# A change to a kernel

A Trainium2 kernel in Tile. Each change is traced through the code before it is run; then its result is given, and at the end why.

## The inputs

From the reference program:

~~~python
D_MODEL = 1024
BATCH = 1
SEQ = 2048
DEPTH = 1
HEAD_DIM = 64
A_HEADS = 6
A_WIDTH = A_HEADS * HEAD_DIM
GMLP_CHUNK = 128
POOL_WINDOWS = (2, 4, 8, 16)
B_GROUPS = len(POOL_WINDOWS)
B_GROUP_DIM = 64
B_WIDTH = B_GROUPS * B_GROUP_DIM
DILATED_CONFIGS = ((128, 1), (512, 4), (2048, 16))
C_HEADS_PER_GROUP = 2
C_GROUPS = len(DILATED_CONFIGS)
C_HEADS = C_GROUPS * C_HEADS_PER_GROUP
C_WIDTH = C_HEADS * HEAD_DIM
C_OUT_WIDTH = C_HEADS_PER_GROUP * HEAD_DIM
MIX_WIDTH = A_WIDTH + B_WIDTH + C_WIDTH
IN_WIDTH = 2 * A_WIDTH + B_WIDTH + 3 * C_WIDTH
OUT_WIDTH = A_WIDTH + B_WIDTH + C_OUT_WIDTH
N_BUCKETS = 32
MAX_DISTANCE = 1024
MEM_LEN = 256
X_HEADS = 4
X_HEAD_DIM = D_MODEL // X_HEADS
D_FF = 128 * ((8 * D_MODEL // 3 + 127) // 128)
CONV_WIDTH = 3
EPS = 1e-6
NEG_INF = -1e30
kernel_name = "hybrid_gmlp_pool_dilated_encoder"
~~~

The reference program's inputs, by name, type and shape:

~~~text
x: float32 [1, 2048, 1024]
mem: float32 [1, 256, 1024]
rel_table: float32 [32, 6]
mem_norm_g: float32 [1024]
norm_mix_g: float32 [1, 1024]
w_in: float32 [1, 1024, 2176]
b_in: float32 [1, 2176]
gmlp_v_g: float32 [1, 6, 64]
gmlp_w_s: float32 [1, 6, 128, 128]
gmlp_b_s: float32 [1, 6, 128]
pool_w: float32 [1, 4, 64, 64]
pool_b: float32 [1, 4, 64]
pool_scale: float32 [1, 256]
w_out: float32 [1, 768, 1024]
b_out: float32 [1, 1024]
norm_mem_g: float32 [1, 1024]
xattn_w_q: float32 [1, 1024, 1024]
xattn_w_kv: float32 [1, 1024, 2048]
xattn_w_o: float32 [1, 1024, 1024]
xattn_b_o: float32 [1, 1024]
norm_ffn_g: float32 [1, 1024]
ffn_w_up: float32 [1, 1024, 5632]
ffn_b_up: float32 [1, 5632]
ffn_conv_w: float32 [1, 3, 5632]
ffn_conv_b: float32 [1, 5632]
ffn_w_down: float32 [1, 2816, 1024]
ffn_b_down: float32 [1, 1024]
final_norm_g: float32 [1024]
~~~

## The kernel

This version passes the check below. Parts that the changes do not touch are left out, as marked.

~~~python
import math
from contextlib import ExitStack
import numpy as np
import concourse.bass as bass
import concourse.tile as tile
from concourse import mybir
from concourse.masks import make_identity
F32 = mybir.dt.float32
F32R = mybir.dt.float32r
I32 = mybir.dt.int32
AF = mybir.ActivationFunctionType
ALU = mybir.AluOpType
AX = mybir.AxisListType
PSUM = bass.MemoryType.PSUM
DRAM = bass.MemoryType.DRAM
P = 128
S = 2048
D = 1024
KD = D // P
NS = S // P
FF = 2816
NF = FF // P
EPS = 1e-6
class Ctx:
# ... lines 25 to 29 left out
    def rsqrt(self, pool, ss, n, width, tag):
        nc = self.nc
        v = pool.tile([P, n], F32, name="rs_v", tag="rs_v" + tag)
        y = pool.tile([P, n], F32, name="rs_y", tag="rs_y" + tag)
        c = pool.tile([P, n], F32, name="rs_c", tag="rs_c" + tag)
        nc.vector.tensor_scalar(v, ss, 1.0 / width, EPS, op0=ALU.mult, op1=ALU.add)
        nc.vector.tensor_scalar(y.bitcast(I32), v.bitcast(I32), 1, None, op0=ALU.arith_shift_right)
        nc.vector.tensor_scalar(y.bitcast(I32), y.bitcast(I32), -1, 0x5F3759DF, op0=ALU.mult, op1=ALU.add)
        for _ in range(3):
            nc.vector.tensor_tensor(c, y, y, op=ALU.mult)
            nc.vector.scalar_tensor_tensor(c, c, -0.5, v, op0=ALU.mult, op1=ALU.mult)
            nc.vector.scalar_tensor_tensor(y, c, 1.5, y, op0=ALU.add, op1=ALU.mult)
        return y
    def split_w(self, pool, src, hi_tag, name, n, hi_eng="pool", lo_eng="dve"):
        nc = self.nc
        hi = pool.tile([P, n], F32R, name=name + "h", tag=hi_tag + "h")
        lo = pool.tile([P, n], F32R, name=name + "l", tag=hi_tag + "l")
        if hi_eng == "pool":
            nc.gpsimd.tensor_scalar(hi, src, 1.0, 1.0, op0=ALU.mult, op1=ALU.mult)
        else:
            nc.scalar.activation(hi, src, AF.Copy)
        eng = nc.vector if lo_eng == "dve" else nc.gpsimd
        eng.tensor_tensor(lo, src, hi.bitcast(F32), op=ALU.subtract)
        return hi, lo
    def mm3(self, out, a, b, start, stop):
        mm = self.nc.tensor.matmul
        mm(out, a[0], b[0], start=start, stop=False)
        mm(out, a[0], b[1], start=False, stop=False)
        mm(out, a[1], b[0], start=False, stop=stop)
    def norm_rows(self, xts, sq, small, width, tag):
        nc = self.nc
        n = len(xts)
        ss = small.tile([P, n], F32, name="ss", tag="ss" + tag)
        for j, xt in enumerate(xts):
            nc.scalar.activation(sq(), xt, AF.Square, accum_out=ss[:, j:j + 1])
        r = self.rsqrt(small, ss, n, width, tag)
        for j, xt in enumerate(xts):
            nc.gpsimd.tensor_scalar(xt, xt, r[:, j:j + 1], 1.0, op0=ALU.mult, op1=ALU.mult)
    def transpose_split(self, xts, widths, g, psum, ptag, hi, lo):
        nc = self.nc
        tot = sum(widths)
        for k in range(KD):
            pt = psum.tile([P, 512], F32, name="pt", tag=ptag)
            for j, xt in enumerate(xts):
                nc.tensor.transpose(pt[:, j * P:(j + 1) * P], xt[:, k * P:(k + 1) * P], self.ident)
            nc.scalar.activation(hi[:, k, :tot], pt[:, :tot], AF.Copy, scale=g[:, k:k + 1])
            nc.vector.scalar_tensor_tensor(lo[:, k, :tot], pt[:, :tot], g[:, k:k + 1],
                                           hi[:, k, :tot].bitcast(F32), op0=ALU.mult, op1=ALU.subtract)
def ffn(cx, x2, w_up, b_up, conv, w_down, b_down, gn, g_fin, out):
    tc, nc = cx.tc, cx.nc
    H = S // 2
# ... lines 81 to 97 stand in the diff
        gk = one.tile([P, KD], F32, name="gk")
# ... lines 99 to 109 stand in the diff
                xt = stp.tile([P, D], F32, name="st", tag="st")
                nc.sync.dma_start(xt, x2[s * P:(s + 1) * P])
                xts.append(xt)
            m = len(xts)
            ss = sm.tile([P, 2, 4], F32, name="ss", tag="ss")
            for j, xt in enumerate(xts):
                for i in range(2):
                    nc.scalar.activation(tp.tile([P, 512], F32, name="sq", tag="t"), xt[:, i * 512:(i + 1) * 512],
                                         AF.Square, accum_out=ss[:, i, j:j + 1])
            st_ = sm.tile([P, 4], F32, name="st_", tag="st_")
            nc.vector.tensor_tensor(st_[:, :m], ss[:, 0, :m], ss[:, 1, :m], op=ALU.add)
# ... lines 121 to 131 stand in the diff
                nc.scalar.activation(hi[:, k, :n], sl, AF.Copy, scale=gk[:, k:k + 1])
                nc.vector.scalar_tensor_tensor(lo[:, k, :n], sl, gk[:, k:k + 1], hi[:, k, :n].bitcast(F32),
                                               op0=ALU.mult, op1=ALU.subtract)
            return hi, lo
        def up_tile(half, f, hts):
            wh, wl = load_w(wup, "wu", w_up[f])
            u = up.tile([P, H + 4], F32, name="u", tag="u")
            if half == 0:
                nc.gpsimd.memset(u[:, 0:1], 0.0)
            else:
                nc.gpsimd.tensor_copy(u[:, 0:3], carry[:, f, 0:3])
                nc.gpsimd.memset(u[:, H + 1:H + 2], 0.0)
            pos = 1 if half == 0 else 3
            for (c0, n), (hh, hl) in zip(cols[half], hts):
                pu = psu.tile([P, 512], F32, name="pu", tag="pu")
                for k in range(KD):
                    a = (wh[:, k * P:(k + 1) * P], wl[:, k * P:(k + 1) * P])
                    cx.mm3(pu[:, :n], a, (hh[:, k, :n], hl[:, k, :n]), k == 0, k == KD - 1)
                nc.scalar.activation(u[:, pos:pos + n], pu[:, :n], AF.Identity, bias=vec[:, 0, f:f + 1])
                pos += n
            if half == 0:
# ... lines 153 to 163 left out
        def act_tile(half, f, hts):
            gt = up_tile(half, f, hts)
            for t in gt:
                nc.scalar.activation(t, t, AF.Silu)
            vt = up_tile(half, f + NF, hts)
            ah = actp.tile([P, H], F32R, name="ah", tag="ah")
            al = actp.tile([P, H], F32R, name="al", tag="al")
            for i in range(2):
                sl = slice(i * 512, (i + 1) * 512)
                nc.vector.tensor_tensor(gt[i], gt[i], vt[i], op=ALU.mult)
                nc.scalar.activation(ah[:, sl], gt[i], AF.Copy)
                nc.vector.tensor_tensor(al[:, sl], gt[i], ah[:, sl].bitcast(F32), op=ALU.subtract)
            return ah, al
        def down(acc, acts, wds):
            for s in range(8):
                for d in range(2):
                    pd = psd.tile([P, 512], F32, name="pd", tag="pd")
                    for i, (a, w) in enumerate(zip(acts, wds)):
                        sl = slice(s * P, (s + 1) * P)
                        dl = slice(d * 512, (d + 1) * 512)
# ... lines 184 to 211 stand in the diff
                                         AF.Square, accum_out=ss[:, i:i + 1])
                nc.vector.tensor_tensor(ss[:, 2:3], ss[:, 0:1], ss[:, 1:2], op=ALU.add)
# ... lines 214 to 220 stand in the diff
    with ExitStack() as es:
        pool = lambda name, bufs, **k: es.enter_context(tc.tile_pool(name=name, bufs=bufs, **k))
        one = pool("a_one", 1)
        hp = pool("a_h", 2)
# ... lines 225 to 268 stand in the diff
            for k in range(KD):
                sl = slice(k * P, (k + 1) * P)
                cx.mm3(pz, (wh[:, sl], wl[:, sl]), (ht[0][:, k], ht[1][:, k]), k == 0, k == KD - 1)
            z = evp.tile([P, 512], F32, name="zt", tag="zt")
            nc.scalar.activation(z, pz, AF.Identity, bias=bt[:, b:b + 1])
            nc.scalar.dma_start(zt[b, :, c * 512:(c + 1) * 512], z)
        def za(c, ht):
            u = vp.tile([P, 4, AH, 64], F32, name="u", tag="u")
            v = vp.tile([P, 4, AH, 64], F32, name="v", tag="v")
            for j in range(4):
                for i, t in ((1, v), (0, u)):
                    pz = ps.tile([P, 512], F32, name="pz", tag="pz")
                    for k in range(KD):
                        sl = slice(j * P, (j + 1) * P)
                        cx.mm3(pz[:, :AW], (ht[0][:, k, sl], ht[1][:, k, sl]),
                               tuple(w[:, k % 2, :] for w in wa[i][k // 2]), k == 0, k == KD - 1)
                    tj = t[:, j].rearrange("p h e -> p (h e)")
                    nc.vector.tensor_tensor(tj, pz[:, :AW], ba[:, i * AW:(i + 1) * AW], op=ALU.add)
                    nc.scalar.activation(tj, tj, AF.Gelu_apprx_tanh)
            sq = vp.tile([P, 4, AH, 64], F32, name="vsq", tag="vl")
            nc.gpsimd.tensor_tensor(sq, v, v, op=ALU.mult)
            ss = sm.tile([P, 4, AH], F32, name="vss", tag="vss")
# ... lines 291 to 293 left out
            nc.vector.tensor_tensor(v, v, r4.unsqueeze(3).to_broadcast([P, 4, AH, 64]), op=ALU.mult)
            nc.gpsimd.tensor_tensor(v, v, vg.rearrange("p (h e) -> p h e", h=AH).unsqueeze(1)
                                    .to_broadcast([P, 4, AH, 64]), op=ALU.mult)
            vh = vp.tile([P, 4, AH, 64], F32R, name="vh", tag="vh")
            vl = vp.tile([P, 4, AH, 64], F32R, name="vl", tag="vl")
            nc.scalar.activation(vh, v, AF.Copy)
            nc.vector.tensor_tensor(vl, v, vh.bitcast(F32), op=ALU.subtract)
            return u, vh, vl
        def gate(c, u, vh, vl):
            for h in range(AH):
                pg = pst.tile([P, 512], F32, name="pt", tag="pt")
                p4 = pg[:, :256].rearrange("p (n e) -> p n e", n=4)
                sl = slice(h * P, (h + 1) * P)
                cx.mm3(p4, (ws[0][:, sl], ws[1][:, sl]), (vh[:, :, h], vl[:, :, h]), True, True)
                nc.vector.scalar_tensor_tensor(u[:, :, h], p4, bs[:, h:h + 1], u[:, :, h], op0=ALU.add, op1=ALU.mult)
            for i in range(3):
                pt = pst.tile([P, 512], F32, name="pt", tag="pt")
                for j in range(4):
                    uj = u[:, j].rearrange("p h e -> p (h e)")
                    nc.tensor.transpose(pt[:, j * P:(j + 1) * P], uj[:, i * P:(i + 1) * P], cx.ident)
# ... lines 314 to 327 stand in the diff
        nc.sync.dma_start(vg, v_g.to_broadcast([P, AW]))
# ... lines 329 to 334 stand in the diff
            for b in range(11):
                t_block(c, b, ht)
                if b == 1 and c < 3:
# ... lines 338 to 369 stand in the diff
        pool = lambda name, bufs, **k: es.enter_context(tc.tile_pool(name=name, bufs=bufs, **k))
        one = pool("m_one", 1)
# ... lines 372 to 382 stand in the diff
        psp = pool("m_psp", 2, space=PSUM)
        pso = pool("m_pso", 2, space=PSUM)
        psk = pool("m_psk", 2, space=PSUM)
        BW = 2560
        og = {g: dr.tile([S, 132], F32, name=f"og{g}") for g in (1, 2)}
        def group(g):
            d = DIL[g]
            L = S // d
            pad = 0 if d == 16 else 64
            LP = L + 2 * pad
            nkt = 1 if d == 16 else 2
            W = nkt * P
            nt = LP // P
            nb = L // P
            def stage(b, pd, dup):
                t = big.tile([P, BW], F32, name="big", tag="big")
                n = (L + 2 * pd) * d
                if pd:
                    nc.gpsimd.memset(t[:, :pd * d], 0.0)
                    nc.gpsimd.memset(t[:, n - pd * d:n], 0.0)
# ... lines 403 to 408 left out
            q, kh, kl = [], [], []
            for a in range(2):
                s = stage(5 + g, pad, a)
                h = qk.tile([P, d, LP], F32R, name=f"kh{a}", tag=f"kh{a}")
                lo = qk.tile([P, d, LP], F32R, name=f"kl{a}", tag=f"kl{a}")
# ... lines 414 to 427 left out
            for i0 in range(0, n, 4):
# ... lines 429 to 433 left out
                nc.scalar.activation(vh[:, i0:i0 + m], pt[:, :m], AF.Copy)
                nc.vector.tensor_tensor(vl[:, i0:i0 + m], pt[:, :m], vh[:, i0:i0 + m].bitcast(F32), op=ALU.subtract)
            mid = qk.tile([P, 2, 256], F32, name="mid", tag="mid")
            for a in range(2):
                off = 192 - pad
                src = tt[g, a, off:off + P * (WB - 1)].rearrange("(q w) -> q w", w=WB - 1)
                nc.sync.dma_start(mid[:, a, :W], src[:, :W])
            masks = [mid, mid, mid]
            if pad:
                for i, sl in ((0, slice(0, 64)), (2, slice(192, 256))):
                    m = qk.tile([P, 2, 256], F32, name=f"mk{i}", tag=f"mk{i}")
                    nc.gpsimd.tensor_copy(m, mid)
                    nc.gpsimd.memset(m[:, :, sl], -1e30)
                    masks[i] = m
            def block(r, b, oe):
                mk = masks[0 if b == 0 else 2 if b == nb - 1 else 1]
                pl = psl.tile([P, 2, 256], F32, name="pl", tag="pl")
                qs = slice(b * P, (b + 1) * P)
                ks = slice(b * P, b * P + W)
# ... lines 453 to 465 stand in the diff
                    for t in range(nkt):
                        nc.tensor.transpose(pt[:, a * nkt + t], lg[:, a, t * P:(t + 1) * P], cx.ident)
                n2 = 2 * nkt
                ph = wk.tile([P, 4, P], F32R, name="ph", tag="ph")
                pl_ = wk.tile([P, 4, P], F32R, name="pl_", tag="pl_")
                nc.scalar.activation(ph[:, :n2], pt[:, :n2], AF.Copy)
                nc.vector.tensor_tensor(pl_[:, :n2], pt[:, :n2], ph[:, :n2].bitcast(F32), op=ALU.subtract)
                po = pso.tile([P, P], F32, name="po", tag="po")
                for a in range(2):
                    es_ = slice(a * 64, (a + 1) * 64)
                    for t in range(nkt):
                        i = a * nkt + t
                        vi = r * nt + b + t
                        cx.mm3(po[:, es_], (ph[:, i], pl_[:, i]), (vh[:, vi, es_], vl[:, vi, es_]),
                               t == 0, t == nkt - 1)
                nc.scalar.activation(oe[:, 0:128], po, AF.Copy)
            return block
        def attention():
            for g in (2, 1):
                blk = group(g)
                d = DIL[g]
                ogv = og[g].rearrange("(l d) c -> d l c", d=d)
                for r in range(d):
                    for b in range(S // d // P):
                        oe = ox.tile([P, 132], F32, name="oe", tag="oe", bufs=4)
                        blk(r, b, oe)
                        nc.scalar.dma_start(ogv[r, b * P:(b + 1) * P, :], oe)
            blk = group(0)
            for c in range(4):
                e = [ox.tile([P, 4, 132], F32, name=f"e{g}", tag=f"e{g}", bufs=2 if g == 0 else 1) for g in range(3)]
                for g in (1, 2):
                    nc.sync.dma_start(e[g], og[g][c * 512:(c + 1) * 512, :].rearrange("(n p) c -> p n c", p=P))
# ... lines 498 to 508 stand in the diff
                    nc.vector.tensor_tensor(wd[:, g], e[g][:, :, 130:132], dm[:, g], op=ALU.mult)
                nc.vector.tensor_tensor(wd[:, 0], wd[:, 0], wd[:, 1], op=ALU.add)
                nc.vector.tensor_tensor(wd[:, 0], wd[:, 0], wd[:, 2], op=ALU.add)
                nc.vector.reciprocal(wd[:, 1], wd[:, 0])
                for g in range(3):
                    nc.vector.tensor_tensor(dm[:, g], dm[:, g], wd[:, 1], op=ALU.mult)
                y = [t[:, :, :128].rearrange("p n (a e) -> p n a e", a=2) for t in e]
                for g in range(3):
                    eng = nc.gpsimd if g == 1 else nc.vector
                    eng.tensor_tensor(y[g], y[g], dm[:, g].unsqueeze(3).to_broadcast([P, 4, 2, 64]), op=ALU.mult)
                nc.vector.tensor_tensor(y[0], y[0], y[2], op=ALU.add)
                nc.vector.tensor_tensor(y[0], y[0], y[1], op=ALU.add)
                pt = psp.tile([P, 4, P], F32, name="pt", tag="pt")
                for j in range(4):
                    nc.tensor.transpose(pt[:, j], e[0][:, j, :128], cx.ident)
                yo = wk.tile([P, 512], F32, name="yo", tag="yo", bufs=1)
                nc.scalar.activation(yo, pt.rearrange("p a e -> p (a e)"), AF.Copy)
                nc.scalar.dma_start(yt[5, :, c * 512:(c + 1) * 512], yo)
        def pooling(i):
            bw = pp.tile([P, P], F32, name="bw", tag="bw")
# ... lines 529 to 531 left out
            wh, wl = cx.split_w(pp, bw, "pw", "pw", P)
# ... lines 533 to 538 left out
            for c in range(4):
# ... lines 540 to 550 left out
                for step in range(2 + 2 * i):
                    lo, hi = ((1, 0), (1, 1), (2, 2), (4, 4))[step]
                    v0, v1 = v0 + lo, v1 - hi
                    last = step == 1 + 2 * i
# ... lines 555 to 562 left out
                if c == 0:
                    nc.vector.tensor_tensor(sv[:, 0:8], sv[:, 0:8], vec[:, 4:12], op=ALU.mult)
                if c == 3:
                    nc.vector.tensor_tensor(sv[:, 504:], sv[:, 504:], vec[:, 12:20], op=ALU.mult)
                nc.vector.scalar_tensor_tensor(sv, sv, vec[:, 2:3], z[:, M:M + 512], op0=ALU.mult, op1=ALU.subtract)
                h, l = cx.split_w(pp, sv, "pzs", "pzs", 512)
                pt = psk.tile([P, 512], F32, name="pp", tag="pk")
                cx.mm3(pt, (wh, wl), (h, l), True, True)
                yo = wk.tile([P, 512], F32, name="yp", tag="ev", bufs=2)
                nc.vector.tensor_scalar(yo, pt, vec[:, 0:1], vec[:, 1:2], op0=ALU.add, op1=ALU.mult)
                nc.scalar.dma_start(yt[3 + i, :, c0:c0 + 512], yo)
        attention()
        pooling(0)
        pooling(1)
        def load_w(src):
            t = st.tile([P, D], F32, name="st", tag="st")
            nc.sync.dma_start(t, src)
            return cx.split_w(kwp, t, "kw", "kw", D)
        gk = one.tile([P, KD], F32, name="gk")
        nc.sync.dma_start(gk, gm)
# ... lines 583 to 595 stand in the diff
        ml = kvp.tile([P, KD, 256], F32R, name="ml")
        for k in range(KD):
            pt = psk.tile([P, 512], F32, name="pt", tag="pk")
            for j, mt in enumerate(mts):
                nc.tensor.transpose(pt[:, j * P:(j + 1) * P], mt[:, k * P:(k + 1) * P], cx.ident)
            nc.scalar.activation(mh[:, k], pt[:, :256], AF.Copy, scale=gk[:, k:k + 1])
# ... lines 602 to 618 stand in the diff
                        pt = psk.tile([P, 512], F32, name="pt", tag="pk")
# ... lines 620 to 628 stand in the diff
                                                 scale=gq[:, 2 * dp + j:2 * dp + j + 1])
                        nc.scalar.dma_start(a_d[2 * dp * P:(2 * dp + 2) * P, h * 256:(h + 1) * 256]
                                            .rearrange("(a p) m -> p a m", p=P), ev)
                else:
                    for mb in range(2):
# ... lines 634 to 643 stand in the diff
                            nc.scalar.activation(evf, pt, AF.Copy)
                            r0 = h * 256 + mb * P
                            nc.scalar.dma_start(vo_d[r0:r0 + P, hs], evf)
def shape_constants():
    dl = np.arange(WB) - 192
    onehot = np.zeros((3, 32, WB), np.float32)
    for g, d in enumerate(DIL):
        rel = dl * d
        ret = (rel > 0).astype(np.int32) * 16
        n = np.abs(rel)
        large = 8 + (np.log(np.maximum(n, 1) / 8) / math.log(1024 / 8) * 8).astype(np.int32)
        b = ret + np.where(n < 8, n, np.minimum(large, 15))
        onehot[g, b, np.arange(WB)] = (np.abs(dl) <= 64)
    mrow = np.where(np.abs(dl) <= 64, 0.0, -1e30).astype(np.float32)[None]
    edge = np.ones((P, 2, 16), np.float32)
    invw = np.ones((P, 2), np.float32)
    for gi, w in enumerate((2, 4, 8, 16)):
        pos = np.arange(S)
        cnt = np.clip(pos + w // 2, 0, S) - np.clip(pos - w // 2, 0, S)
        rows = slice((gi % 2) * 64, (gi % 2) * 64 + 64)
# ... lines 664 to 667 left out
def mix_out_xattn(cx, x, yt, w_out, b_out, a_d, vo_d, b_o, x1_d, x2_d):
    tc, nc = cx.tc, cx.nc
    with ExitStack() as es:
        pool = lambda name, bufs, **k: es.enter_context(tc.tile_pool(name=name, bufs=bufs, **k))
        res = pool("c_res", 1)
        st = pool("c_st", 2)
        sm = pool("c_s", 4)
        def load_w(pl, tag, src, **k):
            t = st.tile([P, D], F32, name="st", tag="st")
            nc.sync.dma_start(t, src)
            return cx.split_w(pl, t, tag, tag, D, **k)
        with ExitStack() as ea:
# ... lines 680 to 687 left out
            for s in range(NS):
                sl = slice(s * P, (s + 1) * P)
# ... lines 690 to 695 left out
                xt = yp.tile([P, D], F32, name="xt", tag="xt")
                nc.sync.dma_start(xt, x[sl])
                nc.gpsimd.tensor_tensor(xt, xt, bo, op=ALU.add)
                for h in range(2):
                    hs = slice(h * 512, (h + 1) * 512)
                    pt = ps.tile([P, 512], F32, name="pt", tag="pt")
# ... lines 702 to 710 left out
        xp = pool("c_x", 3)
        wk = pool("c_w", 2)
        ps = pool("c_ps", 2, space=PSUM)
        pst = pool("c_pst", 2, space=PSUM)
# ... lines 715 to 717 left out
        def evac(src, hi, lo, half):
            hs = slice(4 * half, 4 * half + 4)
# ... lines 720 to 723 left out
                pt = pst.tile([P, 4, P], F32, name="pt", tag="pt")
# ... lines 725 to 728 left out
        def head(s):
            sl = slice(s * P, (s + 1) * P)
            xt = xp.tile([P, D], F32, name="x1", tag="x1")
# ... lines 732 to 735 left out
            ss = sm.tile([P, 1], F32, name="ss", tag="ss")
# ... lines 737 to 740 left out
            pl = ps.tile([P, 4, 256], F32, name="pl", tag="pl")
            plf = pl.rearrange("p h m -> p (h m)")
            for h in range(2):
                hs = slice(h * 512, (h + 1) * 512)
                for k in range(KD):
                    cx.mm3(plf[:, hs], (hh[:, k], hl[:, k]), (am[k][0][:, hs], am[k][1][:, hs]), k == 0, k == KD - 1)
            mx = sm.tile([P, 4], F32, name="mx", tag="mx")
            for h in range(2):
                nc.vector.tensor_reduce(mx[:, 2 * h:2 * h + 2], pl[:, 2 * h:2 * h + 2], axis=AX.X, op=ALU.max)
            nm = sm.tile([P, 4], F32, name="nm", tag="nm")
            nc.vector.tensor_scalar(nm, mx, r, -1.0, op0=ALU.mult, op1=ALU.mult)
            dn = sm.tile([P, 4], F32, name="dn", tag="dn")
            for h in range(4):
                nc.scalar.activation(p[:, h], pl[:, h], AF.Exp, bias=nm[:, h:h + 1], scale=r,
                                     accum_out=dn[:, h:h + 1])
            rd = sm.tile([P, 4], F32, name="rd", tag="rd")
# ... lines 757 to 761 left out
        def tail(s, xt, p):
            sl = slice(s * P, (s + 1) * P)
# ... lines 764 to 766 left out
            for h in range(2):
                hs = slice(h * 512, (h + 1) * 512)
                po = psv.tile([P, 512], F32, name="po", tag="po")
                for k in range(KD):
                    cx.mm3(po, (ph[:, k], pl_[:, k]), (vm[k][0][:, hs], vm[k][1][:, hs]), k == 0, k == KD - 1)
                nc.vector.tensor_tensor(xt[:, hs], xt[:, hs], po, op=ALU.add)
            nc.scalar.dma_start(x2_d[sl], xt)
        prev = None
        for s in range(NS):
            cur = head(s)
            if prev:
                tail(s - 1, *prev)
            prev = cur
        tail(NS - 1, *prev)
def body(tc, x, gmix, w_t, b_t, w_a, b_a, v_g, w_s, b_s, rel, oh, mrow, pw, pb, psc, edge, invw, mem, gm, w_kv, w_qt,
         w_o, gmem, w_out, b_out, b_o, w_up, b_up, conv, w_down, b_down, gffn, gfin, out):
    with tc.tile_pool(name="const", bufs=1) as const, tc.tile_pool(name="scratch", bufs=1, space=DRAM) as dr:
        cx = Ctx(tc, const)
        tt = dr.tile([3, 2, P * WB + P], F32, name="tt")
        zt = dr.tile([11, P, S], F32, name="zt")
        yt = dr.tile([6, P, S], F32, name="yt")
        a_d = dr.tile([D, D], F32, name="a_d")
# ... lines 789 to 796 stand in the diff
def _layout(i):
    col = lambda v: v.reshape(-1, P).T
    blk = lambda w: w.reshape(KD, P, -1, P).transpose(2, 1, 0, 3).reshape(-1, P, D)
    w_in, b_in = i["w_in"][0], i["b_in"][0]
    onehot, mrow, edge, invw = shape_constants()
    f = dict(
        x=i["x"][0], gmix=col(i["norm_mix_g"][0]),
        w_t=blk(w_in[:, 768:]), b_t=col(b_in[768:]),
        w_a=w_in[:, :768].reshape(KD, P, 2, 384).transpose(2, 1, 0, 3).reshape(2, P, KD * 384), b_a=b_in[None, :768],
        v_g=i["gmlp_v_g"].reshape(1, 384), w_s=i["gmlp_w_s"][0].transpose(2, 0, 1).reshape(P, 768),
        b_s=i["gmlp_b_s"][0].T,
        rel=i["rel_table"], oh=onehot, mrow=mrow,
        pw=i["pool_w"][0], pb=i["pool_b"].reshape(2, P).T, psc=i["pool_scale"].reshape(2, P).T,
        edge=edge, invw=invw,
        mem=i["mem"][0], gm=col(i["mem_norm_g"]), w_kv=blk(i["xattn_w_kv"][0]), w_qt=i["xattn_w_q"][0].T,
        w_o=i["xattn_w_o"][0], gmem=col(i["norm_mem_g"][0]),
        w_out=i["w_out"][0], b_out=i["b_out"], b_o=i["xattn_b_o"],
        w_up=blk(i["ffn_w_up"][0]), b_up=i["ffn_b_up"][0].reshape(1, 2 * NF, P).transpose(2, 0, 1),
        conv=np.concatenate([i["ffn_conv_w"][0], i["ffn_conv_b"]]).reshape(4, 2 * NF, P).transpose(2, 0, 1),
        w_down=i["ffn_w_down"][0], b_down=i["ffn_b_down"], gffn=col(i["norm_ffn_g"][0]),
# ... lines 817 to 819 left out
def kernel(**inputs):
# ... lines 821 to 824 left out
    for name, a in _layout({k: np.asarray(v) for k, v in inputs.items()}).items():
        a = np.ascontiguousarray(a)
        arrays[f"in_{name}_dram"] = a
        args.append(nc.dram_tensor(f"in_{name}_dram", a.shape, mybir.dt.from_np(a.dtype), kind="ExternalInput").ap())
    args.append(nc.dram_tensor("out_0_dram", (1, S, D), F32, kind="ExternalOutput").ap()[0])
# ... lines 830 to 833 left out
~~~

## The check

Each version is built for the chip and then run in the instruction-level simulator with its race detector on. The run must end, and the outputs must be finite and agree with the reference within bounds. A version can fail by a data race, a semaphore race, a deadlock, NaN or inf, wrong values, a read of memory that it has not written, or a refusal by the build. The simulator fills memory that was never written with NaN and refuses most reads of bytes that still belong to an earlier tile. Tile gives a tile its slot at its first write; tiles of one tag take their slots in the order in which the code first writes them, while other ready work may be reordered; a deadlock over slots is found when the kernel is built. The race detector takes semaphore waits and drains, with what follows from them, as order. Queue order serves between TensorE's matmuls and transposes, except in the row-tile case below; on another engine it does not order a compute instruction's write after an earlier compute instruction's read, whatever the distance. It also counts as data races, when nothing orders them, two engines on one PSUM bank and 32-partition quadrant, reads included; two matmuls from different row tiles of one tiling mode into one bank and quadrant; and two Pool instructions in which different Q7 cores both read or both write the same 16 partitions, the cores being counted from each operand's start partition. A wait on an engine's compute instruction covers its earlier compute instructions. Most reads of SBUF or PSUM bytes last written under another tensor's name are refused, padding included.

## Change 1, to the kernel above

~~~diff
--- before.py
+++ after.py
@@ -81,17 +81,19 @@
     with ExitStack() as es:
         pool = lambda name, bufs, **k: es.enter_context(tc.tile_pool(name=name, bufs=bufs, **k))
         one = pool("f_one", 1)
-        hp = pool("f_h", 3)
         stp = pool("f_st", 3)
         wup = pool("f_wu", 3)
+        hp = pool("f_h", 1)
         wdp = pool("f_wd", 3)
         actp = pool("f_act", 3)
         accp = pool("f_acc", 8)
         up = pool("f_u", 2)
         tp = pool("f_t", 4)
         sm = pool("f_s", 2)
-        psu = pool("f_psu", 4, space=PSUM)
-        psd = pool("f_psd", 4, space=PSUM)
+        fin = pool("f_fin", 2)
+        psu = pool("f_psu", 3, space=PSUM)
+        psd = pool("f_psd", 3, space=PSUM)
+        pst = pool("f_pst", 2, space=PSUM)
         vec = one.tile([P, 5, 2 * NF], F32, name="vec")
         nc.sync.dma_start(vec[:, 0:1], b_up)
         nc.sync.dma_start(vec[:, 1:5], conv)
@@ -99,11 +101,12 @@
         nc.sync.dma_start(gk, gn)
         carry = one.tile([P, 2 * NF, 4], F32, name="carry")
         cols = {0: [(0, 384), (384, 384), (768, 258)], 1: [(1026, 382), (1408, 384), (1792, 256)]}
+        last = [None]
         def load_w(pl, tag, src):
             st = stp.tile([P, D], F32, name="st", tag="st")
-            nc.sync.dma_start(st, src)
+            last[0] = nc.sync.dma_start(st, src)
             return cx.split_w(pl, st, tag, tag, D)
-        def prep_cols(start, n):
+        def prep_cols(ti, start, n):
             s0, s1 = start // P, (start + n + P - 1) // P
             xts = []
             for s in range(s0, s1):
@@ -121,11 +124,12 @@
             r = cx.rsqrt(sm, st_[:, :m], m, D, f"{m}")
             for j, xt in enumerate(xts):
                 nc.gpsimd.tensor_scalar(xt, xt, r[:, j:j + 1], 1.0, op0=ALU.mult, op1=ALU.mult)
-            hi = hp.tile([P, KD, 384], F32R, name="hth", tag="hth")
-            lo = hp.tile([P, KD, 384], F32R, name="htl", tag="htl")
+            w = 258 if ti == 2 else 384
+            hi = hp.tile([P, KD, w], F32R, name=f"hth{ti}", tag=f"hth{ti}")
+            lo = hp.tile([P, KD, w], F32R, name=f"htl{ti}", tag=f"htl{ti}")
             off = start - s0 * P
             for k in range(KD):
-                pt = psd.tile([P, 512], F32, name="pt", tag="pd")
+                pt = pst.tile([P, 512], F32, name="pt", tag="pt")
                 for j, xt in enumerate(xts):
                     nc.tensor.transpose(pt[:, j * P:(j + 1) * P], xt[:, k * P:(k + 1) * P], cx.ident)
                 sl = pt[:, off:off + n]
@@ -184,28 +188,21 @@
                         cx.mm3(pd, (a[0][:, sl], a[1][:, sl]), (w[0][:, dl], w[1][:, dl]),
                                i == 0, i == len(acts) - 1)
                     nc.vector.tensor_tensor(acc[s][:, dl], acc[s][:, dl], pd, op=ALU.add)
-        for half in range(2):
-            hts = [prep_cols(c, n) for c, n in cols[half]]
+        def load_acc(half):
+            bd = fin.tile([P, D], F32, name="bd", tag="fin")
+            nc.sync.dma_start(bd, b_down.to_broadcast([P, D]))
             acc = []
             for s in range(8):
                 a = accp.tile([P, D], F32, name="acc", tag="acc")
                 nc.sync.dma_start(a, x2[half * H + s * P:half * H + (s + 1) * P])
+                nc.gpsimd.tensor_tensor(a, a, bd, op=ALU.add)
                 acc.append(a)
-            pend = None
-            for g in range(0, NF, 2):
-                acts = [act_tile(half, g, hts)]
-                if pend:
-                    down(acc, *pend)
-                acts.append(act_tile(half, g + 1, hts))
-                pend = (acts, [load_w(wdp, "wd", w_down[f * P:(f + 1) * P]) for f in (g, g + 1)])
-            down(acc, *pend)
-            bd = stp.tile([P, D], F32, name="st", tag="st")
-            nc.sync.dma_start(bd, b_down.to_broadcast([P, D]))
-            gf = stp.tile([P, D], F32, name="st", tag="st")
+            return acc
+        def final(half, acc):
+            gf = fin.tile([P, D], F32, name="gf", tag="fin")
             nc.sync.dma_start(gf, g_fin.to_broadcast([P, D]))
             for s in range(8):
                 a = acc[s]
-                nc.gpsimd.tensor_tensor(a, a, bd, op=ALU.add)
                 ss = sm.tile([P, 4], F32, name="fs", tag="fs")
                 for i in range(2):
                     nc.scalar.activation(tp.tile([P, 512], F32, name="sq", tag="t"), a[:, i * 512:(i + 1) * 512],
@@ -214,7 +211,26 @@
                 r = cx.rsqrt(sm, ss[:, 2:3], 1, D, "f")
                 nc.vector.scalar_tensor_tensor(a, a, r, gf, op0=ALU.mult, op1=ALU.mult)
                 nc.sync.dma_start(out[half * H + s * P:half * H + (s + 1) * P], a)
-def mix_in(cx, x, gn, w_t, b_t, w_a, b_a, v_g, w_s, b_s, zt, yt):
+        hts = [prep_cols(i, c, n) for i, (c, n) in enumerate(cols[0])]
+        for half in range(2):
+            acc = None
+            pend = None
+            for g in range(0, NF, 2):
+                acts = [act_tile(half, g, hts)]
+                if acc is None:
+                    acc = load_acc(half)
+                if pend:
+                    down(acc, *pend)
+                acts.append(act_tile(half, g + 1, hts))
+                pend = (acts, [load_w(wdp, "wd", w_down[f * P:(f + 1) * P]) for f in (g, g + 1)])
+            if half == 0:
+                with tc.issue_after(last[0].ins):
+                    hts = [prep_cols(i, c, n) for i, (c, n) in enumerate(cols[1])]
+            down(acc, *pend)
+            final(half, acc)
+DIL = (1, 4, 16)
+WB = 384
+def mix_in(cx, x, gn, w_t, b_t, w_a, b_a, v_g, w_s, b_s, rel, onehot, mrow, tt, zt, yt):
     tc, nc = cx.tc, cx.nc
     AH = 6
     AW = 384
@@ -225,44 +241,53 @@
         stp = pool("a_st", 3)
         xp = pool("a_x", 4)
         wtp = pool("a_wt", 3)
-        evp = pool("a_ev", 3)
+        evp = pool("a_ev", 2)
+        sqp = pool("a_sq", 1)
         vp = pool("a_v", 1)
         sm = pool("a_s", 2)
         ps = pool("a_ps", 5, space=PSUM)
         pst = pool("a_pst", 3, space=PSUM)
+        dr = pool("a_dr", 1, space=DRAM)
         gk = one.tile([P, KD], F32, name="gk")
         nc.sync.dma_start(gk, gn)
-        def load_w(pl, tag, src, n=D):
+        def load_w(pl, tag, src, n=D, **k):
             st = stp.tile([P, D], F32, name="st", tag="st")
             nc.sync.dma_start(st[:, :n], src)
-            return cx.split_w(pl, st[:, :n], tag, tag, n)
-        def prep(c):
-            xts = []
+            return cx.split_w(pl, st[:, :n], tag, tag, n, **k)
+        def prep_load(c, j, xts):
+            xt = xp.tile([P, D], F32, name="xt", tag="xt")
+            nc.sync.dma_start(xt, x[(4 * c + j) * P:(4 * c + j + 1) * P])
+            xts.append(xt)
+        def prep_tiles():
+            return (hp.tile([P, KD, 512], F32R, name="hth", tag="hth"), hp.tile([P, KD, 512], F32R, name="htl", tag="htl"))
+        def prep_group(xts, j0, ht):
+            hi, lo = ht
+            m = len(xts)
             ss = sm.tile([P, 2, 4], F32, name="ss", tag="ss")
-            for j in range(4):
-                xt = xp.tile([P, D], F32, name="xt", tag="xt")
-                s = 4 * c + j
-                nc.sync.dma_start(xt, x[s * P:(s + 1) * P])
-                xts.append(xt)
             for j, xt in enumerate(xts):
                 for i in range(2):
-                    nc.scalar.activation(evp.tile([P, 512], F32, name="sq", tag="zt"), xt[:, i * 512:(i + 1) * 512],
+                    nc.scalar.activation(sqp.tile([P, 512], F32, name="sq", tag="sq"), xt[:, i * 512:(i + 1) * 512],
                                          AF.Square, accum_out=ss[:, i, j:j + 1])
             s4 = sm.tile([P, 4], F32, name="s4", tag="s4")
-            nc.vector.tensor_tensor(s4, ss[:, 0], ss[:, 1], op=ALU.add)
-            r = cx.rsqrt(sm, s4, 4, D, "p")
+            nc.vector.tensor_tensor(s4[:, :m], ss[:, 0, :m], ss[:, 1, :m], op=ALU.add)
+            r = cx.rsqrt(sm, s4[:, :m], m, D, "p")
             for j, xt in enumerate(xts):
                 nc.gpsimd.tensor_scalar(xt, xt, r[:, j:j + 1], 1.0, op0=ALU.mult, op1=ALU.mult)
-            hi = hp.tile([P, KD, 512], F32R, name="hth", tag="hth")
-            lo = hp.tile([P, KD, 512], F32R, name="htl", tag="htl")
+            cs = slice(j0 * P, (j0 + m) * P)
             for k in range(KD):
                 pt = pst.tile([P, 512], F32, name="pt", tag="pt")
                 for j, xt in enumerate(xts):
                     nc.tensor.transpose(pt[:, j * P:(j + 1) * P], xt[:, k * P:(k + 1) * P], cx.ident)
-                nc.scalar.activation(hi[:, k], pt, AF.Copy, scale=gk[:, k:k + 1])
-                nc.vector.scalar_tensor_tensor(lo[:, k], pt, gk[:, k:k + 1], hi[:, k].bitcast(F32),
+                nc.scalar.activation(hi[:, k, cs], pt[:, :m * P], AF.Copy, scale=gk[:, k:k + 1])
+                nc.vector.scalar_tensor_tensor(lo[:, k, cs], pt[:, :m * P], gk[:, k:k + 1], hi[:, k, cs].bitcast(F32),
                                                op0=ALU.mult, op1=ALU.subtract)
-            return hi, lo
+        def prep(c):
+            xts = []
+            for j in range(4):
+                prep_load(c, j, xts)
+            ht = prep_tiles()
+            prep_group(xts, 0, ht)
+            return ht
         def t_block(c, b, ht):
             wh, wl = load_w(wtp, "wt", w_t[b])
             pz = ps.tile([P, 512], F32, name="pz", tag="pz")
@@ -314,14 +339,27 @@
                 y = evp.tile([P, 512], F32, name="yt", tag="zt")
                 nc.scalar.activation(y, pt, AF.Copy)
                 nc.scalar.dma_start(yt[i, :, c * 512:(c + 1) * 512], y)
-        ht = prep(0)
+        ht = prep_tiles()
+        xts = []
         wa = [[], []]
-        for i in (1, 0):
-            for q in range(4):
-                wa[i].append(tuple(t.rearrange("p (k c) -> p k c", k=2)
-                                   for t in load_w(one, f"wa{i}{q}", w_a[i, :, q * 768:(q + 1) * 768], 768)))
+        def load_wa(i, q, **k):
+            wa[i].append(tuple(t.rearrange("p (k c) -> p k c", k=2)
+                               for t in load_w(one, f"wa{i}{q}", w_a[i, :, q * 768:(q + 1) * 768], 768, **k)))
+        prep_load(0, 0, xts)
+        load_wa(1, 0, hi_eng="act")
+        load_wa(1, 1, hi_eng="act")
+        prep_load(0, 1, xts)
+        prep_group(xts[:1], 0, ht)
+        load_wa(1, 2)
+        load_wa(1, 3)
         ba = one.tile([P, 2 * AW], F32, name="ba")
         nc.sync.dma_start(ba, b_a.to_broadcast([P, 2 * AW]))
+        prep_load(0, 2, xts)
+        prep_load(0, 3, xts)
+        prep_group(xts[1:2], 1, ht)
+        for q in range(4):
+            load_wa(0, q, hi_eng=("act", "pool")[q % 2])
+        prep_group(xts[2:], 2, ht)
         bt = one.tile([P, 11], F32, name="bt")
         nc.sync.dma_start(bt, b_t)
         vg = one.tile([P, AW], F32, name="vg")
@@ -329,6 +367,22 @@
         bs = one.tile([P, AH], F32, name="bs")
         nc.sync.dma_start(bs, b_s)
         ws = load_w(one, "ws", w_s, AH * P)
+        def bias_rows():
+            rt = sm.tile([32, 6], F32, name="rt", bufs=1)
+            nc.sync.dma_start(rt, rel)
+            for g in range(3):
+                oh = evp.tile([32, WB], F32, name="oh", tag="zt")
+                nc.sync.dma_start(oh, onehot[g])
+                pr = pst.tile([2, WB], F32, name="pr", tag="pt")
+                nc.tensor.matmul(pr, rt[:, 2 * g:2 * g + 2], oh, start=True, stop=True)
+                mr = evp.tile([2, WB], F32, name="mr", tag="zt")
+                nc.sync.dma_start(mr, mrow.to_broadcast([2, WB]))
+                nc.vector.tensor_tensor(mr, pr, mr, op=ALU.add)
+                rd = dr.tile([2, WB], F32, name=f"rd{g}")
+                nc.scalar.dma_start(rd, mr)
+                for a in range(2):
+                    nc.scalar.dma_start(tt[g, a, :P * WB].rearrange("(q w) -> q w", w=WB),
+                                        rd[a:a + 1, :].to_broadcast([P, WB]))
         for c in range(4):
             g = za(c, ht)
             nxt = None
@@ -338,32 +392,9 @@
                     nxt = prep(c + 1)
                 if b == 2:
                     gate(c, *g)
+                if b == 6 and c == 1:
+                    bias_rows()
             ht = nxt
-DIL = (1, 4, 16)
-WB = 384
-def bias_tiles(cx, rel, onehot, mrow, tt):
-    tc, nc = cx.tc, cx.nc
-    with ExitStack() as es:
-        p = es.enter_context(tc.tile_pool(name="b_s", bufs=1))
-        pd = es.enter_context(tc.tile_pool(name="b_d", bufs=1, space=DRAM))
-        pp = es.enter_context(tc.tile_pool(name="b_p", bufs=1, space=PSUM))
-        rt = p.tile([32, 6], F32, name="rt")
-        nc.sync.dma_start(rt, rel)
-        mr = p.tile([2, WB], F32, name="mr")
-        nc.sync.dma_start(mr, mrow.to_broadcast([2, WB]))
-        for g in range(3):
-            oh = p.tile([32, WB], F32, name="oh")
-            nc.sync.dma_start(oh, onehot[g])
-            pr = pp.tile([2, WB], F32, name="pr")
-            nc.tensor.matmul(pr, rt[:, 2 * g:2 * g + 2], oh, start=True, stop=True)
-            row = p.tile([2, WB], F32, name="row")
-            nc.vector.tensor_tensor(row, pr, mr, op=ALU.add)
-            rd = pd.tile([2, WB], F32, name=f"rd{g}")
-            nc.sync.dma_start(rd, row)
-            for a in range(2):
-                t = p.tile([P, WB], F32, name="t")
-                nc.sync.dma_start(t, rd[a:a + 1, :].to_broadcast([P, WB]))
-                nc.sync.dma_start(tt[g, a, :P * WB].rearrange("(q w) -> q w", w=WB), t)
 def mixer(cx, zt, yt, tt, pw, pb, psc, edge, invw, mem, gm, w_kv, w_qt, w_o, gx, a_d, vo_d):
     tc, nc = cx.tc, cx.nc
     with ExitStack() as es:
@@ -372,11 +403,12 @@
         big = pool("m_big", 2)
         qk = pool("m_qk", 1)
         wk = pool("m_wk", 2)
+        lgp = pool("m_lg", 3)
         ox = pool("m_ox", 1)
         sm = pool("m_sm", 4)
-        st = pool("m_st", 2)
+        st = pool("m_st", 3)
         kvp = pool("m_kv", 1)
-        kwp = pool("m_kw", 2)
+        kwp = pool("m_kw", 3)
         pp = pool("m_pp", 1)
         dr = pool("m_dr", 1, space=DRAM)
         psl = pool("m_psl", 2, space=PSUM)
@@ -453,13 +485,13 @@
                 for a in range(2):
                     nc.tensor.matmul(pl[:, a, :W], q[a][:, r, qs], kh[a][:, r, ks], start=True, stop=False)
                     nc.tensor.matmul(pl[:, a, :W], q[a][:, r, qs], kl[a][:, r, ks], start=False, stop=True)
-                lg = wk.tile([P, 2, 256], F32, name="lg", tag="lg")
-                nc.vector.tensor_tensor(lg[:, :, :W], pl[:, :, :W], mk[:, :, :W], op=ALU.add)
-                nc.vector.tensor_reduce(oe[:, 128:130], lg[:, :, :W], axis=AX.X, op=ALU.max)
-                nm = sm.tile([P, 2], F32, name="nm", tag="nm")
-                nc.vector.tensor_scalar(nm, oe[:, 128:130], -1.0, None, op0=ALU.mult)
+                lg = lgp.tile([P, 2, 256], F32, name="lg", tag="lg")
                 for a in range(2):
-                    nc.scalar.activation(lg[:, a, :W], lg[:, a, :W], AF.Exp, bias=nm[:, a:a + 1],
+                    nc.vector.tensor_tensor_reduce(out=lg[:, a, :W], in0=pl[:, a, :W], in1=mk[:, a, :W], scale=-1.0,
+                                                   scalar=3e38, op0=ALU.add, op1=ALU.min,
+                                                   accum_out=oe[:, 128 + a:129 + a])
+                for a in range(2):
+                    nc.scalar.activation(lg[:, a, :W], lg[:, a, :W], AF.Exp, scale=-1.0, bias=oe[:, 128 + a:129 + a],
                                          accum_out=oe[:, 130 + a:131 + a])
                 pt = psp.tile([P, 4, P], F32, name="pt", tag="pt")
                 for a in range(2):
@@ -498,11 +530,11 @@
                 for j in range(4):
                     blk(0, 4 * c + j, e[0][:, j])
                 mx = sm.tile([P, 4, 2], F32, name="mx", tag="mx")
-                nc.vector.tensor_tensor(mx, e[0][:, :, 128:130], e[1][:, :, 128:130], op=ALU.max)
-                nc.vector.tensor_tensor(mx, mx, e[2][:, :, 128:130], op=ALU.max)
+                nc.vector.tensor_tensor(mx, e[0][:, :, 128:130], e[1][:, :, 128:130], op=ALU.min)
+                nc.vector.tensor_tensor(mx, mx, e[2][:, :, 128:130], op=ALU.min)
                 dm = sm.tile([P, 3, 4, 2], F32, name="dm", tag="dm")
                 for g in range(3):
-                    nc.vector.tensor_tensor(dm[:, g], e[g][:, :, 128:130], mx, op=ALU.subtract)
+                    nc.vector.tensor_tensor(dm[:, g], mx, e[g][:, :, 128:130], op=ALU.subtract)
                 nc.scalar.activation(dm, dm, AF.Exp)
                 wd = sm.tile([P, 3, 4, 2], F32, name="wd", tag="wd")
                 for g in range(3):
@@ -583,13 +615,17 @@
         gq = one.tile([P, KD], F32, name="gq")
         nc.sync.dma_start(gq, gx)
         mts = []
-        ss = sm.tile([P, 2], F32, name="mss", tag="mss")
+        ss = sm.tile([P, 2, 2], F32, name="mss", tag="mss")
+        s2 = sm.tile([P, 2], F32, name="ms2", tag="ms2")
         for j in range(2):
             mt = st.tile([P, D], F32, name="st", tag="st")
             nc.sync.dma_start(mt, mem[j * P:(j + 1) * P])
-            nc.scalar.activation(kvp.tile([P, D], F32, name="sq", tag="sq"), mt, AF.Square, accum_out=ss[:, j:j + 1])
+            for i in range(2):
+                nc.scalar.activation(wk.tile([P, 512], F32, name="sq", tag="ev"), mt[:, i * 512:(i + 1) * 512], AF.Square,
+                                     accum_out=ss[:, i, j:j + 1])
             mts.append(mt)
-        rr = cx.rsqrt(sm, ss, 2, D, "m")
+        nc.vector.tensor_tensor(s2, ss[:, 0], ss[:, 1], op=ALU.add)
+        rr = cx.rsqrt(sm, s2, 2, D, "m")
         for j, mt in enumerate(mts):
             nc.gpsimd.tensor_scalar(mt, mt, rr[:, j:j + 1], 1.0, op0=ALU.mult, op1=ALU.mult)
         mh = kvp.tile([P, KD, 256], F32R, name="mh")
@@ -602,17 +638,17 @@
             nc.vector.scalar_tensor_tensor(ml[:, k], pt[:, :256], gk[:, k:k + 1], mh[:, k].bitcast(F32),
                                            op0=ALU.mult, op1=ALU.subtract)
         for kind in range(2):
-            kh = kvp.tile([P, KD, 256], F32R, name="kvh", tag="kvh")
-            kl = kvp.tile([P, KD, 256], F32R, name="kvl", tag="kvl")
-            for e in range(8):
-                wh, wl = load_w(w_kv[kind * 8 + e])
-                pt = psk.tile([P, 512], F32, name="pt", tag="pk")
-                for k in range(KD):
-                    sl = slice(k * P, (k + 1) * P)
-                    cx.mm3(pt[:, :256], (wh[:, sl], wl[:, sl]), (mh[:, k], ml[:, k]), k == 0, k == KD - 1)
-                nc.scalar.activation(kh[:, e], pt[:, :256], AF.Copy)
-                nc.vector.tensor_tensor(kl[:, e], pt[:, :256], kh[:, e].bitcast(F32), op=ALU.subtract)
             for h in range(4):
+                kh = kvp.tile([P, 2, 256], F32R, name="kvh", tag="kvh", bufs=2)
+                kl = kvp.tile([P, 2, 256], F32R, name="kvl", tag="kvl", bufs=2)
+                for e in range(2):
+                    wh, wl = load_w(w_kv[kind * 8 + 2 * h + e])
+                    pt = psk.tile([P, 512], F32, name="pt", tag="pk")
+                    for k in range(KD):
+                        sl = slice(k * P, (k + 1) * P)
+                        cx.mm3(pt[:, :256], (wh[:, sl], wl[:, sl]), (mh[:, k], ml[:, k]), k == 0, k == KD - 1)
+                    nc.scalar.activation(kh[:, e], pt[:, :256], AF.Copy)
+                    nc.vector.tensor_tensor(kl[:, e], pt[:, :256], kh[:, e].bitcast(F32), op=ALU.subtract)
                 ws = [load_w((w_qt if kind == 0 else w_o)[(2 * h + i) * P:(2 * h + i + 1) * P, :]) for i in range(2)]
                 if kind == 0:
                     for dp in range(4):
@@ -620,9 +656,8 @@
                         for j in range(2):
                             sl = slice((2 * dp + j) * P, (2 * dp + j + 1) * P)
                             for i in range(2):
-                                e = 2 * h + i
                                 cx.mm3(pt[:, j * 256:(j + 1) * 256], (ws[i][0][:, sl], ws[i][1][:, sl]),
-                                       (kh[:, e], kl[:, e]), i == 0, i == 1)
+                                       (kh[:, i], kl[:, i]), i == 0, i == 1)
                         ev = wk.tile([P, 2, 256], F32, name="ev", tag="ev", bufs=2)
                         for j in range(2):
                             nc.scalar.activation(ev[:, j], pt[:, j * 256:(j + 1) * 256], AF.Copy,
@@ -634,10 +669,9 @@
                         for hf in range(2):
                             pt = psk.tile([P, 512], F32, name="pt", tag="pk")
                             for i in range(2):
-                                e = 2 * h + i
                                 ms = slice(mb * P, (mb + 1) * P)
                                 hs = slice(hf * 512, (hf + 1) * 512)
-                                cx.mm3(pt, (kh[:, e, ms], kl[:, e, ms]), (ws[i][0][:, hs], ws[i][1][:, hs]),
+                                cx.mm3(pt, (kh[:, i, ms], kl[:, i, ms]), (ws[i][0][:, hs], ws[i][1][:, hs]),
                                        i == 0, i == 1)
                             ev = wk.tile([P, 2, 256], F32, name="ev", tag="ev", bufs=2)
                             evf = ev.rearrange("p a b -> p (a b)")
@@ -789,8 +823,7 @@
         vo_d = dr.tile([D, D], F32, name="vo_d")
         x1_d = dr.tile([S, D], F32, name="x1_d")
         x2_d = dr.tile([S, D], F32, name="x2_d")
-        bias_tiles(cx, rel, oh, mrow, tt)
-        mix_in(cx, x, gmix, w_t, b_t, w_a, b_a, v_g, w_s, b_s, zt, yt)
+        mix_in(cx, x, gmix, w_t, b_t, w_a, b_a, v_g, w_s, b_s, rel, oh, mrow, tt, zt, yt)
         mixer(cx, zt, yt, tt, pw, pb, psc, edge, invw, mem, gm, w_kv, w_qt, w_o, gmem, a_d, vo_d)
         mix_out_xattn(cx, x, yt, w_out, b_out, a_d, vo_d, b_o, x1_d, x2_d)
         ffn(cx, x2_d, w_up, b_up, conv, w_down, b_down, gffn, gfin, out)
~~~

### Trace

1. Hunks in order.
- ffn pools: f_h becomes bufs=1, new f_fin (2), PSUM psu 3, psd 3, pst 2.
- load_w records `last[0]`; prep_cols takes `ti`.
- hth/htl get one tag per ti, width 384/384/258; transposes move to pst tag "pt".
- load_acc adds b_down first; final holds gf; both use tag "fin".
- New ffn loop: half-1 prep_cols before the last down, under issue_after.
- mix_in pools: evp 2, sqp 1, a_dr; prep split into load, tiles, group.
- Prologue interleaves x loads, wa loads and three prep_group calls.
- bias_rows replaces bias_tiles, called at c=1, b=6; DRAM-to-DRAM broadcast into tt.
- mixer pools: m_lg 3, m_st 3, m_kw 3.
- block: tensor_tensor_reduce with negated logits; merge uses min.
- mem norm in two halves, sq on tag "ev" of wk.
- kvh/kvl per head, bufs=2; body drops bias_tiles.

2. ffn PSUM: 3+3+2 tiles of [P,512] fp32, 8 banks. Fits exactly.

3. ffn SBUF growth per partition. Old h: 3×2×8×384×4 = 73728 B. New: 2×8×4×(384+384+258) = 65664 B (8256 B per ti=2 tile, a multiple of 32). Saves 8064 B; fin adds 2×4096 = 8192 B. Net +128 B. Printed parts: st 12288, wu 24576, wd 24576, act 24576, acc 32768, u 8224+, t 8192, h 65664, fin 8192, vec 880, gk 32, carry 704: about 210,700 B before f_s and const ident 512. The limit is about 208 KiB = 212,992 B. f_s: a few tags of 32 B × 2, under 1 KiB. Total near 212,000; lines 153 to 163 are left out, so the sum cannot be closed. The margin is tight, growth 128 B.

4. Widths: half 0 n = 384, 384, 258; half 1 n = 382, 384, 256; each fits w. Tiles per prep_cols: (768,258) gives s0=6, s1=9, 3 tiles; (1026,382) s0=8, s1=11, 3; (1792,256) 2. st has 3 slots, enough.

5. Deadlock at the half boundary? Code order at g=20: act(20), down(pend 18,19), act(21), wd loads 20,21, then half-1 prep. wd has 3 slots: wd19 and wd18 are released by down(18,19), which precedes. st slots of wd loads free after split_w. hth0 of half 1 waits on the last up matmul of act(21), which needs nothing later. x loads follow `last[0]` on the sync queue and need only st slots. down(20,21) uses psd, prep uses pst: no shared tag. Closed.

6. load_acc(1) runs after act_tile(1,0). acc slots free at final(0)'s stores, written earlier in code. fin order: bd0, gf0, bd1, gf1; bd1 takes bd0's slot, free after 8 adds; gf1 takes gf0's. act slots: ah20, ah21 live, ah0 third. No cycle. b_down is added once per half before the norm; same sum.

7. Prologue of mix_in. prep_group(xts[:1],0) writes columns 0:128, xts[1:2] at j0=1 writes 128:256, xts[2:] at j0=2 writes 256:512. All 512 columns of each k are written before za reads them. ss columns :m are written and only :m read. rsqrt tag "p" is sized to its largest (n=4). xp has 4 slots for 4 tiles. wa[1] appended q=0..3, wa[0] q=0..3, each tag distinct in `one`. `hi_eng="act"` matches split_w's else branch. Space: evp −2 KiB, sqp +2 KiB; rt 32 B.

8. bias_rows. Tag "zt", 2 slots: oh takes one, mr the other; oh is released after the matmul, mr after the store. Next g reuses them. The earlier z of b=6 frees after its DMA. `tensor_tensor(mr, pr, mr)`: one PSUM input, in place, both at partition 0. pr [2,384] fp32 is 1536 B in one bank. The DMA `tt[...] <- rd[a:a+1].to_broadcast([P, WB])` has a repeating source and a unique destination; the Trainium skill, DMA: Bandwidth & Descriptors, states that a source may repeat. rd is written by the earlier DMA, a tile dependency. tt read: off+128×383 with W columns: last index 192+127×383+127 < 128×384 = 49152 for g=2; pad=64: 128+48641+255 = 49024. Written range. mixer follows mix_in.

9. block arithmetic. lg = −(pl+mk), accum min seeded with 3e38, equal to −max. Masked entries give +1e30. Exp with scale −1, bias −max: exp(pl+mk−max). Correct. Merge: mx = min = −M; dm = mx − e = −M + m_g ≤ 0. Correct. This holds if scale multiplies the op0 result and scalar seeds the reduction; the Trainium skill does not say. oe[128:130] is written by the accumulator before Exp reads it. DVE reads pl half a=0 after matmuls; same bank, one tensor, serialised by Tile. Does the a=1 `start=True` matter? Group a=0 is finished by then; data stays.

10. Tag "ev" in wk. New line: `wk.tile([P, 512], F32, name="sq", tag="ev")` with no bufs. Others use `tag="ev", bufs=2`. m_wk has bufs=2, so the count agrees. Size 2 KiB equal. ss[:, i, j] fully written for i, j in 0..1 before s2. mts hold 2 of 3 st slots.

11. mixer space. lg: 2×2 KiB leaves wk, 3×2 KiB in lgp: +2 KiB. st +4 KiB. kw +8 KiB. sq −4 KiB. kvh/kvl: 16 KiB to 2×2×2 KiB = 8 KiB: −8 KiB. Net +2 KiB, plus ms2 128 B. Known parts: big 20480; kh/kl largest d×LP: g=1 4×640×4 = 10240, four tiles 40960; mid and masks 6144; ph, pl_ 8192, yo 2048, ev 4096; lg 6144; oe 2112, e 8448; st 12288; mh/ml 16384; kv 8192; kw 24576: about 160 KiB-thousands, 160,000 B. q, vh/vl and pp lines are left out; plausibly 45 KiB more, so near the limit but not summable.

12. kv loop. Per h: two w_kv loads, index kind×8+2h+e: (0,0) gives 0,1; (1,3) gives 14,15. kh[:, i] replaces kh[:, 2h+i]. kw slots: wkv e0, e1, then ws0, ws1. ws0 takes the third slot, ws1 takes e0's, freed after its matmuls. Next head's e0 takes e1's slot. Both ws live needs 2 of 3. kh of head h+1 uses the second slot. No cycle.

13. issue_after takes `last[0].ins`; the edge goes from later sync instructions to an earlier one, matching code order, so no cycle. Whether dma_start returns an object with `.ins` is not shown.

14. Weighing. No printed line yields a race, a deadlock or a wrong value. Open risks on the build side include SBUF space in ffn (+128 B at a tight margin) and mixer (+2 KiB), and the tensor_tensor_reduce form with a PSUM input. The riskiest new access is the half-1 write to hth{ti} with one slot, closed by placing prep_cols after the last act_tile of half 0. The forecast is a pass, with a refusal by the build second.

Verdict before the run: it passes the check (chance of passing: 62 in 100).

### Result

The version passed the check.

## Why change 1 passed

A near version deadlocked:

~~~text
DeadlockException: Deadlock detected!
Tile u_10984 (needed by I-10985, InstMemset from kernel.py::144) is waiting for a slot of tag 'u' (without tag= or offset=, a tile's tag is its name) of pool 'f_u' (bufs=2); all of that tag's slots are held by u_10758, u_10855.
Tile st_10663 (needed by I-10664, InstDMACopy from kernel.py::114) is waiting for a slot of tag 'st' (without tag= or offset=, a tile's tag is its name) of pool 'f_st' (bufs=3); all of that tag's slots are held by st_10574, st_10576, st_10578.
[cut]
~~~

From that version to this one:

~~~diff
--- before.py
+++ after.py
@@ -107,5 +107,5 @@
             last[0] = nc.sync.dma_start(st, src)
             return cx.split_w(pl, st, tag, tag, D)
-        def prep_cols(i, start, n):
+        def prep_cols(ti, start, n):
             s0, s1 = start // P, (start + n + P - 1) // P
             xts = []
@@ -125,7 +125,7 @@
             for j, xt in enumerate(xts):
                 nc.gpsimd.tensor_scalar(xt, xt, r[:, j:j + 1], 1.0, op0=ALU.mult, op1=ALU.mult)
-            w = 258 if i == 2 else 384
-            hi = hp.tile([P, KD, w], F32R, name=f"hth{i}", tag=f"hth{i}")
-            lo = hp.tile([P, KD, w], F32R, name=f"htl{i}", tag=f"htl{i}")
+            w = 258 if ti == 2 else 384
+            hi = hp.tile([P, KD, w], F32R, name=f"hth{ti}", tag=f"hth{ti}")
+            lo = hp.tile([P, KD, w], F32R, name=f"htl{ti}", tag=f"htl{ti}")
             off = start - s0 * P
             for k in range(KD):
~~~

The change cuts `hp = pool("f_h", 1)` to one slot per tag, while `up_tile` walks `zip(cols[half], hts)` and needs all three hi/lo pairs live for a whole half. It holds because `tag=f"hth{ti}"` and `tag=f"htl{ti}"` give three distinct tags, and nothing in `prep_cols` rebinds `ti`.

The near version named the parameter `i`. The Square loop `for i in range(2):` inside `prep_cols` rebinds it, so `i` is 1 when `hi` and `lo` are made. All three calls then ask for `hth1` and `htl1`, one slot each.

The rule comes from the code and the check's slot rule: a tile gets its slot at its first write. A slot frees only after its tile's last access, here the last reader. The second `hi` waits for the first, whose readers run to the half's last `act_tile`, and those need the second.

The message is cut and its visible lines are downstream. st_10574, st_10576 and st_10578 are likely the second call's three `xt` tiles: its two "pt" slots fill, the later transposes stall, and st_10663 gets no slot. Weight loads use "st" too, so u_10758 and u_10855 are likely never finished and u_10984 waits. The kernel before the change used the fixed tags "hth" and "htl" with three slots.

The trace in hindsight. Steps 4 to 6 decided it: widths fit, and the one-slot tags free after the last `act_tile` of half 0. Step 1 took "one tag per ti" without testing that `ti` survives `for i in range(2):`, the point on which the near version deadlocked.

Step 11, "oe 2112": 528 B pads to 544 B, so four slots take 2176 B. Step 11 also adds `ms2`, 128 B, but leaves out the `nm` tile that the diff removes from `block`: four slots of 32 B, also 128 B. The net of the listed changes is +2 KiB alone.

Steps 3 and 11 rested on left-out lines; steps 9 and 13 on a guess about the builder. The pass settles both space doubts, `.ins`, and the `tensor_tensor_reduce` reading in the simulator; on the chip, not run.

To carry over. When a tag is built from a variable in a pool with `bufs=1`, read the variable's value at the `tile()` line, after any loop that may rebind the name. Then count the tiles of each resulting tag that must be live together against its slots.
